# A change to a kernel

A Trainium2 kernel in Tile. Each change is traced through the code before it is run; then its result is given, and at the end why.

## The inputs

From the reference program:

~~~python
D_MODEL = 1024
BATCH = 1
SEQ = 1024
DEPTH = 2
PLE_DIM = 256
N_EVEN = (DEPTH + 1) // 2
N_ODD = DEPTH // 2
A_WIDTH = D_MODEL // 2
A_GROUPS = 4
A_GROUP_DIM = A_WIDTH // A_GROUPS
A_CHUNK = 128
B_HEADS = 4
B_HEAD_DIM = (D_MODEL // 2) // B_HEADS
B_WIDTH = B_HEADS * B_HEAD_DIM
B_CONV = 4
B_CHUNK = 64
C_HEADS = 8
C_HEAD_DIM = D_MODEL // (2 * C_HEADS)
C_VALUE_DIM = 2 * C_HEAD_DIM
Q_BLOCK = 128
D_FF = 4 * D_MODEL
EVEN_IN = 2 * A_WIDTH + 4 * B_WIDTH + 2 * B_HEADS
NORM_EPS = 1e-6
RES_SCALE = 0.5
kernel_name = 'hybrid_gmlp_gdn_diffattn_trunk'
_drawn_inputs = setup_inputs
def setup_inputs(seed: int = 0) -> dict:
    key = jax.random.key(seed)
    ks = jax.random.split(key, 32)
    f32 = jnp.float32
    def normal(k, shape, scale):
        return jax.random.normal(k, shape, f32) * scale
    def gain(k, shape):
        return 1.0 + 0.1 * jax.random.normal(k, shape, f32)
    dt = jnp.exp(jax.random.uniform(ks[9], (N_EVEN, B_HEADS), f32,
                                    minval=math.log(1e-3), maxval=math.log(1e-1)))
    return {
        'x': normal(ks[0], (BATCH, SEQ, D_MODEL), 1.0),
        'p': normal(ks[1], (DEPTH, BATCH, SEQ, PLE_DIM), 1.0),
        'ln_mix_e': gain(ks[2], (N_EVEN, D_MODEL)),
        'w_in_e': normal(ks[3], (N_EVEN, D_MODEL, EVEN_IN), D_MODEL ** -0.5),
        'gmlp_v_gain': gain(ks[4], (N_EVEN, A_WIDTH)),
        'gmlp_ws': normal(ks[5], (N_EVEN, A_GROUPS, A_CHUNK, A_CHUNK), A_CHUNK ** -0.5),
        'gmlp_bs': gain(ks[6], (N_EVEN, A_GROUPS, A_CHUNK)),
        'gdn_conv': normal(ks[7], (N_EVEN, B_CONV, 3 * B_WIDTH), B_CONV ** -0.5),
        'gdn_a_log': jnp.log(jax.random.uniform(ks[8], (N_EVEN, B_HEADS), f32, minval=1.0, maxval=16.0)),
        'gdn_dt_bias': dt + jnp.log(-jnp.expm1(-dt)),
        'gdn_out_gain': gain(ks[10], (N_EVEN, B_HEAD_DIM)),
        'w_out_e': normal(ks[11], (N_EVEN, A_WIDTH + B_WIDTH, D_MODEL), (A_WIDTH + B_WIDTH) ** -0.5 * RES_SCALE),
        'ln_mix_o': gain(ks[12], (N_ODD, D_MODEL)),
        'w_qkv_o': normal(ks[13], (N_ODD, D_MODEL, 3 * C_HEADS * C_VALUE_DIM), D_MODEL ** -0.5),
        'attn_q_gain': gain(ks[14], (N_ODD, C_HEAD_DIM)),
        'attn_k_gain': gain(ks[15], (N_ODD, C_HEAD_DIM)),
        'diff_lambda': normal(ks[16], (N_ODD, 4, C_HEAD_DIM), 0.1),
        'attn_sub_gain': gain(ks[17], (N_ODD, C_VALUE_DIM)),
        'w_out_o': normal(ks[18], (N_ODD, C_HEADS * C_VALUE_DIM, D_MODEL), (C_HEADS * C_VALUE_DIM) ** -0.5 * RES_SCALE),
        'ln_mlp': gain(ks[19], (DEPTH, D_MODEL)),
        'w_mlp1': normal(ks[20], (DEPTH, D_MODEL, D_FF), D_MODEL ** -0.5),
        'w_mlp2': normal(ks[21], (DEPTH, D_FF, D_MODEL), D_FF ** -0.5 * RES_SCALE),
        'ln_ple': gain(ks[22], (DEPTH, D_MODEL)),
        'w_ple_gate': normal(ks[23], (DEPTH, D_MODEL, D_MODEL), D_MODEL ** -0.5),
        'w_ple_proj': normal(ks[24], (DEPTH, PLE_DIM, D_MODEL), PLE_DIM ** -0.5 * RES_SCALE),
    }
def setup_inputs(seed=0):
    import zlib
    import numpy as np
    out = dict(_drawn_inputs(seed))
    spreads = {}
    factors = {'gmlp_v_gain': 3.496,
     'attn_q_gain': 3.067,
     'attn_k_gain': 3.262,
     'ln_ple': 5.002,
     'diff_lambda': 3.143}
    for name, (base, spread) in spreads.items():
        noise = np.random.default_rng([zlib.crc32(name.encode()), seed]).standard_normal(out[name].shape)
        drawn = base * np.exp(spread * noise) if base else spread * noise
        out[name] = __import__('jax').numpy.asarray(drawn.astype(out[name].dtype))
    for name, factor in factors.items():
        out[name] = (out[name] * factor).astype(out[name].dtype)
    return out
~~~

## The kernel

This version passes the check below. Parts that the changes do not touch are left out, as marked.

~~~python
import contextlib
import functools
import itertools
import math
from contextlib import ExitStack
import concourse.bass as bass
import concourse.tile as tile
from concourse import mybir
from concourse.masks import make_identity
F32 = mybir.dt.float32
F32R = mybir.dt.float32r
AF = mybir.ActivationFunctionType
# ... lines 13 to 16 left out
P = 128
D = 1024
S = 1024
KT = D // P
NT = S // P
# ... lines 22 to 41 left out
class Ordered:
# ... lines 43 to 46 left out
    def start(self, lag):
        self.lag, self.last, self.before = lag, None, [None] * lag
        self.floor = None
    def slot(self):
        self.before.append(self.last)
    def behind(self, inst, mark):
        self.tc.add_manual_dep(inst.ins, mark, mybir.DependencyInfo(mybir.DependencyClass.NoSync, mybir.DependencyReason.DATA), reason="order of issue")
    def _next(self, inst):
        self.mark = inst.ins.name
        if self.floor:
            self.behind(inst, self.floor)
# ... lines 58 to 61 left out
        elif self.before[-self.lag] is not None:
            self.behind(inst, self.before[-self.lag].name)
    def matmul(self, *a, **k):
        self._next(self.engine.matmul(*a, **k))
    def transpose(self, *a, **k):
        self._next(self.engine.transpose(*a, **k))
class Weight:
# ... lines 69 to 71 left out
        self.tiles = []
        self.pieces = -(-nk // per)
    def split(self, upto=None):
        while len(self.tiles) < min(upto or self.pieces, self.pieces):
            if len(self.raws) == len(self.tiles):
                self.load()
            self.tiles.append(self.T.parts(self.raws[len(self.tiles)], self.lo_engine))
    def load(self):
        ks = slice(len(self.raws) * self.per, min(self.nk, (len(self.raws) + 1) * self.per))
        raw = self.T.raw(ks.stop - ks.start, self.m)
        for ap, c in self.srcs:
            self.T.nc.sync.dma_start(raw[:, :, c : c + ap.shape[1]], ap.rearrange("(k p) m -> p k m", p=P)[:, ks])
        self.raws.append(raw)
    def at(self, k, cols=slice(None)):
# ... lines 86 to 89 left out
class Trunk:
    def __init__(self, tc, ctx):
# ... lines 92 to 95 left out
        self.hp = ctx.enter_context(tc.tile_pool(name="hs", bufs=1))
        ctx.enter_context(tc.tile_pool(name="gap", bufs=1)).tile([P, 8], F32, name="gap")
        self.tp = ctx.enter_context(tc.tile_pool(name="tmp", bufs=TB))
        self.sp = ctx.enter_context(tc.tile_pool(name="small", bufs=2))
        self.rp = ctx.enter_context(tc.tile_pool(name="region", bufs=1))
        self.ps = ctx.enter_context(tc.tile_pool(name="ps", bufs=2, space=PSUM))
        self.wide = ("mm",)
        self.dp = ctx.enter_context(tc.tile_pool(name="dram", bufs=1, space=DRAM))
# ... lines 104 to 114 left out
        self.hs = [None, None]
    def nm(self, s):
        self.n += 1
        return f"{s}_{self.n}"
# ... lines 119 to 121 left out
    def slot(self, tag, shape, dt=F32, name="s"):
        return self.rp.tile(shape, dt, tag=tag, name=self.nm(name))
    def aux(self, shape, tag, name):
        return self.ps.tile(shape, F32, tag=tag, name=self.nm(name))
# ... lines 126 to 128 left out
    def aux_ps(self):
        return self.aux([P, HT], "aux", "aux")
    def raw(self, n, m):
        return self.wp.tile([P, n, m], F32, tag="raw", name=self.nm("raw"), bufs=RB)
    def parts(self, raw, lo_engine):
        hi, lo = (self.wp.tile(list(raw.shape), F32R, tag="w", name=self.nm("w"), bufs=WB) for _ in range(2))
# ... lines 135 to 161 left out
    def mm3(self, ps, a, b, first, last, more=False):
        mm = functools.partial(self.pe.matmul, skip_group_check=more)
        mm(ps, lhsT=a[0], rhs=b[0], start=first, stop=False)
        mm(ps, lhsT=a[0], rhs=b[1], start=False, stop=False)
        mm(ps, lhsT=a[1], rhs=b[0], start=False, stop=last)
    def new_hs(self):
        self.hs_new = [[None] * KT, [None] * KT]
        self.sqs = [None, None]
# ... lines 170 to 172 left out
    def split(self, src, hi, lo, lo_engine=None):
        inst = self.nc.scalar.copy(hi, src)
        mark = self.casts.pop(0) if self.casts else None
        if mark:
            self.pe.behind(inst, mark)
        inst = (lo_engine or self.nc.vector).tensor_tensor(lo, src, f32(hi), ALU.subtract)
        if self.first_lo:
            self.pe.behind(inst, self.first_lo)
            self.first_lo = None
        self.split_mark = inst.ins.name
        return hi, lo
    def put_h(self, k, half, h, gain):
        nc = self.nc
        hi, lo = self.hs_parts(half, k)
        self.hi_mark = nc.scalar.activation(hi, h, AF.Copy, scale=gain).ins.name
        nc.vector.scalar_tensor_tensor(lo, h, gain, f32(hi), ALU.mult, ALU.subtract)
        self.hs_new[half][k] = (hi, lo)
    def add_square(self, half, h):
        nc = self.nc
        if self.sqs[half] is None:
            self.sqs[half] = self.sp.tile([P, HT], F32, tag=f"sqs{half}", name=self.nm("sqs"), bufs=1)
            nc.scalar.activation(self.sqs[half], h, AF.Square)
        else:
            sq = self.tmp()
            nc.scalar.activation(sq, h, AF.Square)
            nc.vector.tensor_tensor(self.sqs[half], self.sqs[half], sq, ALU.add)
    def take_hs(self, half, ms=None, rows=True, far=False):
        self.r[half], self.rb[half] = self.rms(half, self.sqs[half], ms, rows, far)
        self.hs[half] = self.hs_new[half]
    def rms(self, half, sqs, ms=None, rows=True, far=False):
        nc = self.nc
        if ms is None:
            pt = self.aux_ps()
            for t in range(4):
                self.pe.matmul(pt[:, t : t + 1], lhsT=sqs[:, t * P : (t + 1) * P], rhs=self.ones[:, 0:1], start=True, stop=True)
            ms = self.sp.tile([P, 4], F32, tag="ms", name=self.nm("ms"))
            nc.vector.tensor_scalar(ms, pt[:, 0:4], 1.0 / D, EPS, ALU.mult, ALU.add)
        r = self.sp.tile([P, 4], F32, tag=f"r{half}", name=self.nm("r"))
        nc.gpsimd.tensor_tensor(r, ms, self.mhalf[:, 0:4], ALU.pow)
        rb = None
        if rows and far:
            d = self.dp.tile([4, P], F32, name=self.nm("rd"))
            nc.sync.dma_start(d.rearrange("t p -> p t"), r)
            rb = self.sp.tile([P, HT], F32, tag=f"rb{half}", name=self.nm("rb"), bufs=1)
            nc.sync.dma_start(rb, d.rearrange("t p -> (t p)").partition_broadcast(P))
        elif rows:
            pb = self.aux_ps()
            for t in range(4):
                self.pe.matmul(pb[:, t * P : (t + 1) * P], lhsT=r[:, t : t + 1].to_broadcast([P, P]), rhs=self.ident, start=True, stop=True)
            rb = self.sp.tile([P, HT], F32, tag=f"rb{half}", name=self.nm("rb"), bufs=1)
            nc.scalar.copy(rb, pb)
        return r, rb
    def mlp(self, x, x_tags, gain, w1, w2, gain_next, h_dram, p, last):
        nc = self.nc
        NCH = 8
        x11, x21, x12, x22 = x[0][0:4], x[0][4:], x[1][0:4], x[1][4:]
        b11, b21 = self.hs_new[0][0:4], self.hs_new[0][4:]
# ... lines 230 to 235 left out
        def operands():
            t3 = []
            for k in range(4):
# ... lines 239 to 241 left out
                t3.append(self.split(x12[k], *self.hs_parts(1, k)))
            t2 = large(("A4", "A5"))
# ... lines 244 to 257 left out
        gd = [[self.dp.tile([2, P, HT], F32, name=self.nm("gd")) for _ in range(NCH)] for _ in range(7)]
# ... lines 259 to 261 left out
        def block(c, r, k):
            out = []
            for i in range(2):
                out.append(self.raw(2, 256))
# ... lines 266 to 268 left out
        def product(raws, b, ps=None):
            a = [self.parts(raw, nc.vector) for raw in raws]
            new = not ps
            ps = ps or [self.mm_ps() for _ in range(2)]
            for i in range(2):
                for k in range(4):
                    self.mm3(ps[i], [y[:, k % 2, i * P : (i + 1) * P] for y in a[k // 2]], b[k], new and k == 0, k == 3, not new)
                marks.append(self.pe.mark)
# ... lines 277 to 313 left out
        def work():
            g12, g21, g22 = (tiles((f"c{8 + 2 * i}", f"c{9 + 2 * i}"), "g") for i in range(3))
            v, g2 = ([self.sp.tile([P, HT], F32, tag=f"{n}{h}", name=self.nm("v"), bufs=1) for n in ("sqs", "rb")] for h in range(2))
# ... lines 317 to 322 left out
        def combine(c, g11, g12, g21, g22, g2):
            for i in range(2):
                tt(g2[i], g11[i], g12[i], ALU.add)
            save(6, c, g2)
            for i in range(2):
                tt(g22[i], g22[i], g2[i], ALU.subtract)
                tt(g21[i], g21[i], g2[i], ALU.subtract)
            save(4, c, g22)
            save(5, c, g21)
# ... lines 332 to 336 left out
        def rest(c):
# ... lines 338 to 360 left out
            combine(c, g11, g12, g21, g22, g2)
# ... lines 362 to 369 left out
        def chained(c):
# ... lines 371 to 394 left out
            combine(c, g11, g12, g21, g22, g2)
        away = {c: self.dp.tile([4, P, HT], F32, name=self.nm("away")) for c in (2, 3, 4)}
        front(0)
        self.pe.floor = marks[0]
        self.rb[1] = self.rms(1, self.sqs_last)[1]
        self.pe.floor = None
# ... lines 401 to 415 left out
        accs = [self.slot(f"A{i}", [P, 4, HT], F32, "acc") for i in range(4)]
# ... lines 417 to 449 left out
        def product2(n, ps, new=False, beside={}):
            for kt in range(NK):
# ... lines 452 to 464 left out
                marks.append(self.pe.mark)
        def add(m0, h, ps, done=lambda m, h: None):
# ... lines 467 to 477 left out
        x, y = ([self.mm_ps() for _ in range(4)] for _ in range(2))
# ... lines 479 to 490 left out
        y = [self.mm_ps() for _ in range(4)]
        rms = {6: lambda: self.take_hs(0, rows=not last, far=True)}
        if last:
            product2(4, y, True)
            add(4, 1, y, put)
            x = [self.mm_ps() for _ in range(4)]
            product2(2, x, True, rms)
            self.mlp_mark = self.pe.mark
            add(0, 1, x, square)
        else:
            product2(2, y, True)
            add(0, 1, y, put)
            product2(4, x, False, rms)
            self.mlp_mark = self.pe.mark
            add(4, 1, x, put)
        self.hs[1] = self.hs_new[1]
        return acc, pT
    def split_p(self, p):
        nc = self.nc
        hi = self.slot("A4", [P, 2, S], F32R, "phi")
        lo = self.slot("A5", [P, 2, S], F32R, "plo")
# ... lines 512 to 524 left out
        raw = self.tmp().rearrange("p (k m) -> p k m", k=2)
# ... lines 526 to 531 left out
    def ple(self, pT, acc, wg, wpj, gain_next, h_dram):
        nc = self.nc
        gates = []
        def close():
            h, m, ps = gates.pop(0)
            pp = self.aux_ps()
# ... lines 538 to 544 left out
            nc.vector.scalar_tensor_tensor(acc[m][h], t2, 0.5, acc[m][h], ALU.mult, ALU.add)
            nc.sync.dma_start(h_dram[m, :, h * HT : (h + 1) * HT], acc[m][h])
            self.add_square(h, acc[m][h])
        hs, rb, sqs = list(self.hs), list(self.rb), self.sqs[1]
        self.new_hs()
        for h in range(2):
            for j in range(4):
                w = self.weight(wg[:, j * 256 : (j + 1) * 256], KT, 256)
                for ml in range(2):
                    m = 2 * j + ml
                    ps = self.mm_ps()
                    for k in range(KT):
                        self.mm3(ps, w.at(k, slice(ml * P, (ml + 1) * P)), hs[h][k], k == 0, k == KT - 1)
                    n = KT * h + m
                    if n == 0:
                        wq = [self.weight_p(wpj, i) for i in range(4)]
                    if n == 2:
                        rb[1] = self.rms(1, sqs, far=True)[1]
                    while len(gates) > (n < 3):
                        close()
                    gates.append((h, m, ps))
# ... lines 566 to 572 stand in the diff
        R = range(4)
        a11, a12, a22 = self.hs[0][0:4], self.hs[0][4:], self.hs[1][4:]
        v_dram = self.dp.tile([NT, P, D], F32, name="v_dram")
        def tt(out, a, b, op):
            nc.vector.tensor_tensor(out, a, b, op)
            return out
        def raw(j, l, k):
            t = self.raw(1, HT)
            c0 = 2 * D + l * HT
            nc.sync.dma_start(t[:, 0], w_qkv[(4 * j + k) * P : (4 * j + k + 1) * P, c0 : c0 + HT])
            return t[:, 0]
        def ring():
            return self.wp.tile([P, 1, HT], F32R, tag="w", name=self.nm("w"), bufs=WB)[:, 0]
        def right(make):
            return [self.split(make(k), ring(), ring()) for k in R]
        def place(tag):
            if tag[0] == "A":
                t = self.slot(tag, [P, 4, HT], F32R, "s")
                return [t[:, k] for k in R]
            return [self.slot(f"c{k}", [P, HT], F32R, "s") for k in R]
        def left(tags, ts):
# ... lines 594 to 598 left out
        def banks():
            return [self.mm_ps() for _ in R]
        def product(ps, a, b, new=False):
# ... lines 602 to 607 left out
        def store(i, l, q, t):
            nc.sync.dma_start(v_dram[4 * i + q, :, l * HT : (l + 1) * HT], t)
        def close(i, l, ps, plus=None):
            for q in R:
                t = self.tmp()
                f = r[i][:, q : q + 1]
                if plus is None:
                    nc.scalar.activation(t, ps[q], AF.Copy, scale=f)
                else:
                    nc.vector.scalar_tensor_tensor(t, ps[q], f, plus[q], ALU.mult, ALU.add)
                store(i, l, q, t)
        b11 = right(lambda k: raw(0, 0, k))
        t1 = [self.slot(f"c{8 + k}", [P, HT], F32, "t1") for k in R]
        t2 = [self.slot(f"c{4 + k}", [P, HT], F32, "t2") for k in R]
        for k in R:
            tt(t1[k], raw(0, 1, k), raw(0, 0, k), ALU.subtract)
        x, y = banks(), banks()
        u = [self.slot(t, [P, HT], F32, "u") for t in ("c12", "c13", "d0")]
        u.append(self.sp.tile([P, HT], F32, tag="rb0", name=self.nm("u"), bufs=1))
        product(x, a11, b11, True)
        copies(u, x, 0)
        b21 = right(lambda k: raw(1, 0, k))
        for k in R:
# ... lines 631 to 636 stand in the diff
        s1, s2, s3, s4 = ([acc[m + k][h] for k in R] for m, h in ((4, 1), (0, 0), (0, 1), (4, 0)))
        for k in R:
            scaled(s3[k], k, 0, s3[k], ALU.subtract)
            scaled(s2[k], k, 0, s1[k], ALU.subtract)
        for k in R:
            scaled(s4[k], 4 + k, 0, s2[k], ALU.add)
        s2s = left(("A4", "A5"), s2)
        t2s = right(lambda k: t2[k])
        product(x, s2s, t2s)
        copies(u, x, 0)
        s1s = left(("A0", "c"), s1)
        t1s = right(lambda k: t1[k])
        t = [self.slot(f"c{8 + k}", [P, HT], F32, "t") for k in R]
        product(y, s1s, t1s, True)
        copies(t, y, 1)
        def make_t3(k):
            b = raw(1, 1, k)
            return tt(b, b, raw(0, 1, k), ALU.subtract)
        s3s = left(("A4", "A5"), s3)
        t3s = right(make_t3)
        product(x, s3s, t3s)
        close(1, 1, x, t)
        s4s = left(("A3", "A2"), s4)
        b22 = right(lambda k: raw(1, 1, k))
        product(y, s4s, b22)
        close(0, 1, y, u)
        t4s = right(lambda k: tt(t2[k], t2[k], raw(1, 0, k), ALU.add))
        product(x, a22, t4s)
        close(1, 0, x)
        return v_dram
    def ple_out(self, pT, acc, gain, wg, wpj, out):
        nc = self.nc
        o = out.rearrange("(t p) f -> p t f", p=P)
        rh = self.sp.tile([P, NT], F32, tag="rh", name=self.nm("rh"))
        nc.vector.tensor_scalar(rh[:, 0:4], self.r[0], 0.5, None, ALU.mult)
        a11, a12, a22 = self.hs[0][0:4], self.hs[0][4:], self.hs[1][4:]
# ... lines 673 to 683 left out
        def right(n, make):
            b = []
            for k in R:
# ... lines 687 to 689 left out
                else:
                    hi, lo = (self.wp.tile([P, 1, HT], F32R, tag="w", name=self.nm("w"), bufs=WB)[:, 0] for _ in range(2))
                b.append(self.split(src, hi, lo))
# ... lines 693 to 695 left out
        def weight_p(l):
            ws = []
            for k in range(2):
# ... lines 699 to 705 left out
                ws.append(self.split(t[:, 0], hi, lo))
            return ws
        def product(q, a, b, ps=None):
            new = ps is None
# ... lines 710 to 713 left out
        def projected(i, q, wp, cols=slice(0, HT)):
            pp = self.aux_ps()
# ... lines 716 to 725 left out
        def gate(i, q, ps, plus, cols=slice(0, HT)):
            y = self.tmp()
            if plus is not None:
# ... lines 729 to 732 left out
        def put(i, l, q, y, pp, pt, cols=slice(0, HT)):
# ... lines 734 to 743 left out
        u.append(self.sp.tile([P, HT], F32, tag="sqs0", name=self.nm("u"), bufs=1))
        for q in range(3):
            nc.scalar.copy(u[q], pss[q])
        r = self.rms(1, self.sqs[1], rows=False)[0]
        nc.vector.tensor_scalar(rh[:, 4:8], r, 0.5, None, ALU.mult)
        u.append(self.sp.tile([P, HT], F32, tag="sqs1", name=self.nm("u"), bufs=1))
# ... lines 750 to 771 left out
        for q in R:
            ps = product(q, a22, t4s)
            w.append(self.slot(f"c{8 + q}", [P, HT], F32, "w"))
# ... lines 775 to 801 left out
        for q in R:
            pss.append(product(q, s1s, t1s))
# ... lines 804 to 810 left out
        self.pe.floor = self.pe.mark
        pt = transposed(0, 1, 3)
        for y, cols in zip(ys, halves):
            put(0, 1, 3, y, projected(0, 3, wp, cols), pt, cols)
        self.pe.floor = None
    def idle(self, n):
        for _ in range(n):
            self.pe.matmul(self.unread, lhsT=self.ident, rhs=self.ident, start=True, stop=True)
    def load_x(self, rows, half, gain, h_dram, first_gain=None):
# ... lines 820 to 826 left out
        def squares(i, u):
            for t in (2 * u, 2 * u + 1):
                inst = nc.scalar.activation(junk[:, t % 2], rows[t][:, i * HT : (i + 1) * HT], AF.Square, accum_out=ss[:, i, t : t + 1])
# ... lines 830 to 832 left out
        def turn(k, ps, ts):
            for t in ts:
                self.pe.transpose(ps[:, t * P : (t + 1) * P], rows[t][:, k * P : (k + 1) * P], self.ident)
# ... lines 836 to 838 left out
        if not half:
            early = [bank(0), bank(1)]
            for ts, n in ((range(2), WAIT[0]), (range(2, 4), WAIT[1])):
                for k in range(2):
                    turn(k, early[k], ts)
                self.pe.floor = self.pe.mark
                if first_gain:
                    first_gain()
                    self.pe.floor = self.pe.mark
                    first_gain = None
                self.idle(n)
                self.pe.floor = self.pe.mark
        for k in range(KT):
            if early:
                ps = early.pop(0)
            else:
# ... lines 855 to 858 left out
                self.pe.floor = None
            self.put_h(k, half, ps, gain[:, k : k + 1])
            his.append(self.hi_mark)
            if not half and k in (1, 3, 5):
                self.casts.append(self.hi_mark)
            late.append((k, ps))
# ... lines 865 to 869 left out
        with contextlib.nullcontext() if half else self.tc.high_priority(EARLY):
            for i in range(0 if half else 4):
                squares(i // 2, i % 2)
            ms = self.sp.tile([P, 4], F32, tag="ms", name=self.nm("ms"))
            nc.vector.tensor_tensor(ms, ss[:, 0], ss[:, 1], ALU.add)
            nc.vector.tensor_scalar(ms, ms, 1.0 / D, EPS, ALU.mult, ALU.add)
            self.take_hs(half, ms, far=half == 1)
# ... lines 877 to 879 left out
    def attn_consts(self, q_gain, k_gain, lam, sub_gain, lam_init):
# ... lines 881 to 886 left out
        for hd in range(8):
            nc.vector.tensor_scalar(qg[:, hd : hd + 1], qg[:, 7:8], 2.0 ** (hd + 1), None, ALU.mult)
# ... lines 889 to 905 left out
    def attention(self, w_qkv, v_dram, w_out, gain_next, h_dram):
        nc = self.nc
        NB = NT
        hs, r = list(self.hs), list(self.r)
        self.mixed = [[None] * KT, [None] * KT]
        al = self.slot("B", [P, S], F32, "al")
        inst = nc.gpsimd.iota(al, pattern=[[1, S]], base=-(S - P), channel_multiplier=-1, allow_small_or_imprecise_dtypes=True)
        self.pe.behind(inst, self.mlp_mark)
        nc.gpsimd.affine_select(al, al, pattern=[[-1, S]], base=S - P, channel_multiplier=1, compare_op=ALU.is_ge, fill=-1.0e30)
        e2 = self.sp.tile([P, NT], F32, tag="rh", name="e2")
# ... lines 916 to 922 left out
        def proj(label, srcs, t2s, evac):
            def units(w):
                for t2 in t2s:
                    ps = self.mm_ps()
                    for i in range(2):
                        h, c = tok(2 * t2 + i)
                        for k in range(KT):
                            self.mm3(ps[:, 256 * i : 256 * (i + 1)], [x[:, c] for x in hs[h][k]], w.at(k), k == 0, k == KT - 1)
# ... lines 931 to 935 left out
        def proj_qk(hd, qk):
            def evac(t2, ps):
                if not qk:
                    qk.append([self.slot(f"c{2 * (hd % 2) + i}", [P, 4, P], F32, "q") for i in range(2)])
                    qk.append([self.slot(f"c{4 + i}", [P, 4, P], F32, "k") for i in range(2)])
                sq = self.tmp()
                nc.scalar.activation(sq, ps, AF.Square)
                ss = self.sp.tile([P, 2, 4], F32, tag="ss", name=self.nm("ss"))
                nc.vector.tensor_reduce(ss, sq.rearrange("p (t g d) -> p t g d", t=2, g=4), AX.X, ALU.add)
                nc.gpsimd.tensor_tensor(ss, ss, e2[:, 2 * t2 : 2 * t2 + 2].unsqueeze(2).to_broadcast([P, 2, 4]), ALU.add)
                f = self.sp.tile([P, 8], F32, tag="ssf", name=self.nm("ssf"))
                nc.gpsimd.tensor_tensor(f, ss.rearrange("p t g -> p (t g)"), self.mhalf[:, 0:8], ALU.pow)
                def scale():
                    for i in range(2):
                        nc.vector.tensor_tensor(
                            qk[i][t2 // 2][:, 2 * (t2 % 2) : 2 * (t2 % 2) + 2, :].rearrange("p t (g d) -> p t g d", d=64),
                            ps.rearrange("p (t i g d) -> p t i g d", t=2, i=2, d=64)[:, :, i],
                            f.rearrange("p (t i g) -> p t i g", t=2, i=2)[:, :, i].unsqueeze(3).to_broadcast([P, 2, 2, 64]), ALU.mult)
                return scale
            return proj(f"qk{hd}", [w_qkv[:, i * D + hd * P : i * D + (hd + 1) * P] for i in range(2)], range(4), evac)
        half = (slice(0, 64), slice(64, P))
# ... lines 957 to 965 stand in the diff
        def begin(hd):
            qk = qks[hd]
            ks = self.slot(f"A{2 + hd % 2}", [P, 2, S], F32R, "ks")
            def put_k(hf):
                pt = self.aux([P, HT], "tr", "tr")
                for t in range(4):
                    self.pe.transpose(pt[:, t * P : (t + 1) * P], qk[1][hf][:, t, :], self.ident)
                for r in range(2):
                    own, other = half[r], half[1 - r]
                    dst = ks[:, r, hf * HT : (hf + 1) * HT]
                    nc.scalar.activation(dst[own], pt[own], AF.Copy, scale=self.kg[own])
                    nc.vector.scalar_tensor_tensor(dst[other], pt[own], self.kg[own], f32(dst[own]), ALU.mult, ALU.subtract)
            def put_q(b2):
                pt = self.aux([P, HT], "tr", "tr")
                for i in range(2):
                    self.pe.transpose(pt[:, i * P : (i + 1) * P], qk[0][b2 // 2][:, 2 * (b2 % 2) + i, :], self.ident)
                qh = self.slot(f"c{11 + b2 % 2}", [P, 2, 2 * P], F32R, "qh")
                ql = qlow[b2 % 2]
                for r in range(2):
                    own, other = half[r], half[1 - r]
                    g = self.qg[own, hd : hd + 1]
                    nc.scalar.activation(qh[own, r], pt[own, 0 : 2 * P], AF.Copy, scale=g)
                    nc.scalar.activation(qh[other, r], pt[own, 0 : 2 * P], AF.Copy, scale=g)
                    nc.vector.scalar_tensor_tensor(ql[own, r], pt[own, 0 : 2 * P], g, f32(qh[own, r]), ALU.mult, ALU.subtract)
                return qh, ql
            put_k(0)
            heads[hd] = [ks, put_k, put_q, put_q(0)]
        class Block:
# ... lines 994 to 1000 stand in the diff
                        self.sp.tile([P, NB], F32, tag="osq", name=self.nm("osq"))]
                me.sums, me.osq = heads[hd][4:6]
                me.nm = self.sp.tile([P, 2, 2], F32, tag="nm", name=self.nm("nm"))
            def logits(me, r):
                hd, b, n, nm, lg = me.hd, me.b, me.n, me.nm, me.lg[r]
                ks, _, _, (qh, ql) = heads[hd][:4]
                qs = slice((b % 2) * P, (b % 2 + 1) * P)
                nch = (n + HT - 1) // HT
                u0 = (NB - 1 - b) * P
                for c in range(nch):
                    k0, k1 = c * HT, min(n, (c + 1) * HT)
                    ps = self.aux([P, HT], next(qk_tag), "qk")
                    self.pe.matmul(ps[:, : k1 - k0], lhsT=qh[:, r, qs], rhs=ks[:, r, k0:k1], start=True, stop=False)
                    self.pe.matmul(ps[:, : k1 - k0], lhsT=ql[:, r, qs], rhs=ks[:, r, k0:k1], start=False, stop=True)
                    nc.vector.tensor_tensor_reduce(
                        out=lg[:, k0:k1], in0=ps[:, : k1 - k0], in1=al[:, u0 + k0 : u0 + k1], scale=-0.5 ** (hd + 1),
                        scalar=3.0e38 if c == 0 else nm[:, r, 0:1], op0=ALU.add, op1=ALU.min, accum_out=nm[:, r, c : c + 1])
                nc.scalar.activation(lg[:, :n], lg[:, :n], AF.Exp, bias=nm[:, r, nch - 1 : nch], scale=-1.0, accum_out=me.sums[:, b, r : r + 1])
            def combine(me):
                b, n, sums = me.b, me.n, me.sums
                rs = self.sp.tile([P, 1], F32, tag="rs", name=self.nm("rs"))
                nc.vector.reciprocal(rs, sums[:, b, 1:2])
                nc.vector.scalar_tensor_tensor(rs, sums[:, b, 0:1], self.nlam, rs, ALU.mult, ALU.mult)
                nc.vector.scalar_tensor_tensor(me.lg[0][:, :n], me.lg[1][:, :n], rs, me.lg[0][:, :n], ALU.mult, ALU.add)
            def transpose(me):
                me.aT = []
                for c in range((me.n + HT - 1) // HT):
                    k0, k1 = 4 * c, min(me.b + 1, 4 * c + 4)
                    pt = self.aux([P, HT], "tr", "tr")
                    for k in range(k0, k1):
                        self.pe.transpose(pt[:, (k - k0) * P : (k - k0 + 1) * P], me.lg[0][:, k * P : (k + 1) * P], self.ident)
                    me.aT.append(self.slot(next(aT_tag), [P, HT], F32, "aT"))
                    nc.scalar.copy(me.aT[c][:, : (k1 - k0) * P], pt[:, : (k1 - k0) * P])
            def value(me):
# ... lines 1035 to 1044 stand in the diff
                if b % 4 < 3:
                    return
                hf, osq = b // 4, me.osq
                bs = slice(4 * hf, 4 * hf + 4)
                c0 = self.sp.tile([P, 4], F32, tag="c0", name=self.nm("c0"))
                nc.vector.reciprocal(c0, me.sums[:, bs, 0])
                nc.vector.tensor_tensor(osq[:, bs], osq[:, bs], c0, ALU.mult)
                nc.vector.tensor_tensor(osq[:, bs], osq[:, bs], c0, ALU.mult)
                nc.vector.tensor_scalar(osq[:, bs], osq[:, bs], 1.0 / P, EPS, ALU.mult, ALU.add)
                f = self.sp.tile([P, 4], F32, tag="of", name=self.nm("of"))
                nc.gpsimd.tensor_tensor(f, osq[:, bs], self.mhalf[:, 0:4], ALU.pow)
                nc.gpsimd.tensor_tensor(f, f, c0, ALU.mult)
                nc.gpsimd.tensor_tensor(o[hf], o[hf], f.unsqueeze(2).to_broadcast([P, 4, P]), ALU.mult)
                if hd < 7:
                    waiting.append((me.g, hd, hf))
        def put_o(hd, hf, o):
            away = hd < 7
            pt = self.aux([P, HT], "tr", "tr")
            for t in range(4):
                self.pe.transpose(pt[:, t * P : (t + 1) * P], o[:, t, :], self.ident)
            if away:
                u = self.slot(f"c{6 + hf}", [P, HT], F32, "ou")
                hi, lo = [self.tp.tile([P, HT], F32R, tag="t", name=self.nm("o" + n)) for n in ("hi", "lo")]
                nc.scalar.activation(u, pt, AF.Copy, scale=self.sg)
                nc.scalar.copy(hi, u)
                nc.gpsimd.tensor_tensor(lo, u, f32(hi), ALU.subtract)
                nc.sync.dma_start(o_dram[hd, hf, 0], f32(hi))
                nc.sync.dma_start(o_dram[hd, hf, 1], f32(lo))
                return
            hi, lo = parts(hf, hd)
            nc.scalar.activation(hi, pt, AF.Copy, scale=self.sg)
            nc.vector.scalar_tensor_tensor(lo, pt, self.sg, f32(hi), ALU.mult, ALU.subtract)
        def parts(hf, i):
            self.mixed[hf][i] = [self.hp.tile([P, HT], F32R, tag=f"{n}{hf}{i}", name=self.nm("o" + n)) for n in ("hi", "lo")]
            return self.mixed[hf][i]
        def fetch_o(hf, i):
# ... lines 1081 to 1090 stand in the diff
        values(0)
        values(1)
        begin(0)
        marks = [(0, 0), *MARKS]
        state = [0, 0]
        def pump():
            i = state[0] = state[0] + 1
            for (i0, u0), (i1, u1) in zip(marks, marks[1:]):
                if i0 < i <= i1:
                    want = u0 + (u1 - u0) * (i - i0) / (i1 - i0)
                    while state[1] < want:
                        next(fill)
                        state[1] += 1
            if i > TAIL and (state[1] < NQK or i % 4):
                next(tail, None)
        def tails():
            while state[1] < NQK - 8:
                yield
            for i in range(KA[0]):
                fetch_o(0, i)
            while state[1] < NQK:
                yield
            later = iter(range(KA[1]))
            for n, _ in enumerate(self.mix_part(0, KA[0], w_out, h_dram)):
                if n % 4 == 0:
                    for i in itertools.islice(later, 1):
                        fetch_o(1, i)
                yield
            for i in later:
                fetch_o(1, i)
            yield from self.mix_part(1, KA[1], w_out, h_dram)
# ... lines 1122 to 1135 stand in the diff
            if g > 1:
                blocks[g - 2].transpose()
            pump()
            if g < 8 * NB:
# ... lines 1140 to 1145 stand in the diff
            pump()
            if waiting and waiting[0][0] <= g - (4):
                _, i, hf = waiting.pop(0)
                put_o(i, hf, os[i][hf])
            if g < 8 * NB:
                if b % 2 and b < NB - 1:
                    heads[hd][3] = q
                if b == 6 + (hd == 6) and hd < 7:
                    begin(hd + 1)
        for _ in tail:
            pass
        for hf in range(2):
            for i in range(KA[hf], 7):
                fetch_o(hf, i)
        put_o(7, 0, os[7][0])
        put_o(7, 1, os[7][1])
    def mix_part(self, h, n, w_out, h_dram):
        nc = self.nc
        cols = slice(h * HT, (h + 1) * HT)
        res = []
        def load():
            if len(res) < KT:
                res.append(self.slot(f"c{len(res) % (4 if h else 2)}", [P, HT], F32, "res"))
# ... lines 1169 to 1181 left out
    def mix_out(self, h, acc, w_out, h_dram, gain_next, k0=0, late=0):
# ... lines 1183 to 1190 left out
        for m, i in order:
# ... lines 1192 to 1200 left out
            if h == 1 and k0 and (m, i) == (5, 0):
                self.pe.floor = self.rb_mark
            self.mm3(ps, w.at(k, slice(ml * P, (ml + 1) * P)), self.mixed[h][k0 + k], i == 0, i == n - 1)
            self.pe.floor = None
# ... lines 1205 to 1213 left out
        self.sqs_last = self.sqs[h]
        if h == 0:
            self.rb[0] = self.rms(0, self.sqs[0], far=not k0)[1]
            self.rb_mark = self.pe.mark
            def norm(mark=None):
                lows = []
                for m in range(KT):
# ... lines 1221 to 1224 left out
                    elif mark:
                        self.pe.behind(inst, mark)
                    hi, lo = self.hs_new[0][m] = self.hs_parts(0, m)
                    nc.scalar.copy(hi, a)
                    lows.append(nc.vector.tensor_tensor(lo, a, f32(hi), ALU.subtract).ins.name)
# ... lines 1230 to 1237 left out
    def even_mix(self, first, rows_of_rest, rest_of_x, w_in, ws, bs, conv, a_log, dt_bias, v_gain, o_gain, masks, w_out, gain_next, h_dram):
        nc = self.nc
        NC = NT
        G = 4
        HD = 128
# ... lines 1243 to 1257 left out
        hs, r, rb = self.hs, self.r, self.rb
        hs_first = self.hs_new[0]
# ... lines 1260 to 1262 left out
        aux = self.aux
# ... lines 1264 to 1289 left out
        def gates():
# ... lines 1291 to 1302 left out
            for i, ms in enumerate(((U,), (V,), (U, V))):
                for m in ms:
                    self.pe.matmul(pg[:, i], lhsT=m, rhs=flat(g), start=m is ms[0], stop=m is ms[-1])
# ... lines 1306 to 1328 left out
        def proj_qkv(i, j, hfs):
            def units(w):
                for hf in hfs:
                    if (i, hf) not in qkv:
                        qkv[i, hf] = self.slot(f"A{i + 3 * hf}", [P, G, HT], F32, "qkv")
                    first = (i, hf, j) == (1, 0, 0)
                    pss = [self.mm_ps() for _ in range(2)] if first else []
# ... lines 1336 to 1339 left out
                    for ml in range(2):
                        m = i * 4 + j * 2 + ml
                        ps = pss[ml] if first else self.mm_ps()
                        for k in range(0 if first else KT):
                            self.mm3(ps, w.at(k, slice(ml * P, (ml + 1) * P)), hs[hf][k], k == 0, k == KT - 1)
# ... lines 1345 to 1365 left out
        def proj_tok(label, w, t2, done):
            wide = w.m > 256
            ps = [] if wide else [self.mm_ps()]
            for i in range(2):
                t = 2 * t2 + i
                c = slice((t % 4) * P, (t % 4 + 1) * P)
                if wide:
                    ps.append(self.mm_ps())
                o = ps[i][:, 0:264] if wide else ps[0][:, 256 * i : 256 * (i + 1)]
                for k in range(KT):
                    self.mm3(o, [x[:, c] for x in hs[t // 4][k]], w.at(k), k == 0, k == KT - 1)
# ... lines 1377 to 1397 left out
        uv_dram = self.dp.tile([2, NT, P, 512], F32, name="uv_dram")
# ... lines 1399 to 1403 left out
        def proj_uv(col, j):
# ... lines 1405 to 1416 left out
            def with_gates(w):
                yield from beside(units(w), gating, 2, 0 if j else 20)
                if j:
                    for _ in gating:
# ... lines 1421 to 1424 left out
        def norm_v(hf):
            assert len(closed if hf else valued) >= 4
            gv = guv[1, hf] = self.slot(("A2", "A0")[hf], [P, 4, 512], F32, "guv")
# ... lines 1428 to 1451 left out
        def load_u(hf):
            assert len(closed) >= 4
            gu = guv[0, hf] = self.slot(("A1", "A2")[hf], [P, 4, 512], F32, "guv")
            h1 = (256, 512)[hf]
            nc.sync.dma_start(gu[:, :, 0:h1], uv_dram[0, 4 * hf : 4 * hf + 4, :, 0:h1].rearrange("t p f -> p t f"))
        def gate(hf, hs):
            gu, gv = guv[0, hf], guv[1, hf]
            for t in range(4):
                ps = aux([P, G, HD], "aux", "pgm")
                for i in hs:
                    self.pe.matmul(ps[:, i], lhsT=wT[:, i], rhs=gv[:, t, i * HD : (i + 1) * HD], start=True, stop=True)
                for i in hs:
# ... lines 1464 to 1466 left out
            for i in hs:
# ... lines 1468 to 1504 left out
        def blocks(d, u, rows, cols, n=slice(None)):
            return d[u, n, rows, cols].rearrange("n i j -> i n j")
# ... lines 1507 to 1568 left out
        def solve():
# ... lines 1570 to 1574 left out
            for u, p in itertools.product(range(2), range(2)):
                nc.sync.dma_start(ay[p][quad[u][1]], blocks(am_dram, u, slice(64 * p + 32, 64 * p + 64), slice(64 * p, 64 * p + 32)))
            xt = self.slot("A0", [P, 2, 16, 64], F32, "xts")
            nc.gpsimd.memset(xt.rearrange("p a n j -> p (a n j)"), 0.0)
            for u in range(2):
                nc.sync.dma_start(blocks(xt_dram, u, low[1], low[0]), xt[low[u], 0])
            a64 = [self.slot(n, [P, 8, 64], F32, "a64") for n in ("c1", "c6")]
            for i, u in itertools.product(range(2), range(2)):
                nc.sync.dma_start(a64[i][low[u]], blocks(am_dram, u, low[1], low[0], slice(8 * i, 8 * i + 8)))
# ... lines 1584 to 1586 left out
            for j in range(1, 31):
# ... lines 1588 to 1591 left out
                if j % 3 == 1:
                    self.pe.behind(inst, self.pe.mark)
# ... lines 1594 to 1601 left out
        def merge():
# ... lines 1603 to 1606 left out
            def product(*a, **k):
                nonlocal last
                self.pe.floor = last
                self.pe.matmul(*a, start=True, stop=True, **k)
                self.pe.floor = None
            py = [aux([P, 16, 32], "tr", "py") for _ in range(2)]
            for p in (1, 0):
# ... lines 1614 to 1622 left out
                last = self.pe.mark
# ... lines 1624 to 1632 left out
            for p in range(2):
# ... lines 1634 to 1637 left out
                last = self.pe.mark
# ... lines 1639 to 1642 left out
                for u in range(2):
                    nc.sync.dma_start(blocks(xt_dram, u, low[p], low[p]), xt[low[u], p])
# ... lines 1645 to 1651 left out
            last = self.pe.mark
            yield
            z = flat(d).rearrange("p (i n j) -> p i n j", i=2, j=64)
            for i in (1, 0):
# ... lines 1656 to 1658 left out
                last = self.pe.mark
                (nc.vector.tensor_copy if i else nc.scalar.copy)(z[:, i], pz)
                for u in range(2):
                    nc.sync.dma_start(blocks(xt_dram, u, low[0], low[1], slice(8 * i, 8 * i + 8)), z[low[u], i])
# ... lines 1663 to 1695 left out
        def step(c, st):
# ... lines 1697 to 1702 left out
            po = aux([P, G, HD], "sc", "po1")
            for h in range(G):
                self.pe.matmul(po[:, h], lhsT=q[:, h], rhs=st[:, h], start=True, stop=True)
            o = q
            nc.vector.tensor_tensor(o, po, bc(ec[:, c], HD), ALU.mult)
# ... lines 1708 to 1713 left out
            valued.append(c)
            yield
            if c < NC - 1:
# ... lines 1717 to 1722 left out
                states.append(st2)
            po = aux([P, G, HD], "sc", "po2")
            for h in range(G):
                self.pe.matmul(po[:, h], lhsT=qk[:, h], rhs=vn[:, h], start=True, stop=True)
            nc.vector.tensor_tensor(o, o, po, ALU.add)
            outs.append((c, o, vn, rq))
            yield
        def emit_out(c, o, vn, rq):
# ... lines 1731 to 1745 left out
            closed.append(c)
        def mixing():
            t = []
            def acc(m):
                if m % 4 == 0 and len(t) == m // 4:
                    t.append(self.slot(("A1", "A0")[m // 4], [P, 4, HT], F32, "acc"))
# ... lines 1752 to 1755 left out
            for _ in side:
# ... lines 1757 to 1785 left out
        for _ in rest_of_x:
# ... lines 1787 to 1794 left out
        def run(g, slot=True):
# ... lines 1796 to 1806 left out
        def chunk(st, front, n, parts=SLOTS):
            gens = dict(s=st, p=front)
            for what, units in zip(parts, share(n, len(parts))):
                for g in what:
                    run(gens[g], False)
                    self.pe.floor = self.pe.mark
                self.pe.floor = None
# ... lines 1814 to 1818 left out
        ring = self.slot("A0", [P, 4, G, P], F32, "ring")
# ... lines 1820 to 1848 left out
        for _ in fill:
            pass
        for _ in put_b(1):
            pass
def trunk(tc, x, p, ln_mix_e, w_in_e, gmlp_v_gain, gmlp_ws, gmlp_bs, gdn_conv, gdn_a_log, gdn_dt_bias, gdn_out_gain,
          w_out_e, ln_mix_o, w_qkv_o, attn_q_gain, attn_k_gain, diff_lambda, attn_sub_gain, w_out_o, ln_mlp, w_mlp1,
          w_mlp2, ln_ple, w_ple_gate, w_ple_proj, masks, out):
    with ExitStack() as ctx:
        T = Trunk(tc, ctx)
        nc = tc.nc
        h_dram = T.dp.tile([KT, P, S], F32, name="h_dram")
        xs = x[0].rearrange("(h u t p) f -> h u p t f", h=2, u=2, p=P)
        def rows(half, behind_first=None):
            tiles = [T.slot(("A1", "A2", "A4", "A5")[2 * half + u], [P, 2, D], F32, "x") for u in range(2)]
# ... lines 1863 to 1879 left out
        x0 = rows(0, lambda: nc.scalar.dma_start(vr[0:8, 0:P], ln_mix_e[0].rearrange("(k p) -> k p", p=P)))
# ... lines 1881 to 1888 left out
        for _ in T.load_x(x0, 0, gain[0], h_dram, first_gain):
            pass
        x1 = []
        def rows_of_rest():
            x1.extend(rows(1))
# ... lines 1894 to 1900 left out
            pt = T.aux_ps()
# ... lines 1902 to 1906 left out
        for layer in range(2):
            T.wide = ("mm", "tr")
            accs = [None] * 4
            def acc_of(m, h):
                i = 2 * h + m // 4
                if accs[i] is None:
                    accs[i] = T.slot(f"A{i}", [P, 4, HT], F32, "acc")
                return accs[i][:, m % 4]
            if layer:
                T.new_hs()
                for _ in T.mix_out(0, lambda m: acc_of(m, 0), w_out_o[0], h_dram, gain[4], KA[0]):
                    pass
            for _ in T.mix_out(1, lambda m: acc_of(m, 1), (w_out_e, w_out_o)[layer][0], h_dram, gain[3 * layer + 1], KA[1] * layer):
# ... lines 1920 to 1922 left out
            acc, pT = T.mlp(x, (("A0", "A1") if layer else ("A1", "A0"), ("A2", "A3")), gain[3 * layer + 1], w_mlp1[layer], w_mlp2[layer], gain[3 * layer + 2], h_dram, p[layer, 0], layer == 1)
# ... lines 1924 to 1929 left out
            v_dram = T.values(acc, gain[3], w_qkv_o[0])
            T.wide = ("mm",)
            T.attention(w_qkv_o[0], v_dram, w_out_o[0], gain[4], h_dram)
# ... lines 1933 to 1944 left out
def kernel(**inputs):
# ... lines 1946 to 1952 left out
    for name in _INS + ['masks']:
        a = _np.ascontiguousarray(inputs[name]) if name != 'masks' else _masks()
        arrays[f"in_{name}_dram"] = a
        args.append(nc.dram_tensor(f"in_{name}_dram", a.shape, _mybir.dt.from_np(a.dtype), kind="ExternalInput").ap())
    for i, (shape, dtype) in enumerate(_OUTS):
        dt = _mybir.dt.from_np(_np.dtype(dtype))
        args.append(nc.dram_tensor(f"out_{i}_dram", shape, dt, kind="ExternalOutput").ap())
# ... lines 1960 to 1963 left out
~~~

## The check

Each version is built for the chip and then run in the instruction-level simulator with its race detector on. The run must end, and the outputs must be finite and agree with the reference within bounds. A version can fail by a data race, a semaphore race, a deadlock, NaN or inf, wrong values, a read of memory that it has not written, or a refusal by the build. The simulator fills memory that was never written with NaN and refuses most reads of bytes that still belong to an earlier tile. Tile gives a tile its slot at its first write; tiles of one tag take their slots in the order in which the code first writes them, while other ready work may be reordered; a deadlock over slots is found when the kernel is built.

## Change 1, to the kernel above

~~~diff
--- before.py
+++ after.py
@@ -566,7 +566,9 @@
             close()
             for m in range(KT):
                 self.put_h(m, h, acc[m][h], gain_next[:, m : m + 1])
-            self.take_hs(h, rows=False)
+            if h == 0:
+                self.take_hs(0, rows=False)
+        self.hs[1] = self.hs_new[1]
     def values(self, acc, gain, w_qkv):
         nc = self.nc
         r = self.r
@@ -631,6 +633,9 @@
             tt(t2[k], t1[k], raw(1, 1, k), ALU.subtract)
         product(y, a12, b21, True)
         close(0, 0, y, u)
+        self.pe.floor = self.pe.mark
+        self.take_hs(1, rows=False)
+        self.pe.floor = None
         for k in R:
             nc.scalar.activation(acc[k][1], acc[k][1], AF.Copy, scale=gain[:, k : k + 1])
             scaled(acc[4 + k][1], 4 + k, 1, acc[k][1], ALU.add)
@@ -957,9 +962,8 @@
         qlow = [self.slot(t, [P, 2, 2 * P], F32R, "ql") for t in ("c13", "d0")]
         for t in qlow:
             nc.vector.memset(f32(t), 0.0)
-        lgs = [self.slot(f"A{4 + i}", [P, 2, S], F32, "lg") for i in range(2)]
-        lg0 = [lgs[0][:, 0], lgs[0][:, 1], lgs[1][:, 0]]
-        lg1 = lgs[1][:, 1]
+        lgs = [self.slot(t, [P, 2, S], F32, "lg") for t in ("A4", "A5", "A1")]
+        lg0, lg1 = ([x[:, r] for x in lgs] for r in range(2))
         qk_tag = itertools.cycle(("aux", "sc", "aux"))
         aT_tag = itertools.cycle(("c8", "c9", "c10"))
         heads = {}
@@ -994,7 +998,7 @@
             def __init__(me, hd, b):
                 me.hd, me.b, me.g = hd, b, len(blocks)
                 me.n = (b + 1) * P
-                me.lg = [lg0[len(blocks) % 3], lg1]
+                me.lg = [lg0[len(blocks) % 3], lg1[len(blocks) % 3]]
                 if b == 0:
                     heads[hd] += [
                         self.sp.tile([P, NB, 2], F32, tag="sums", name=self.nm("sums")),
@@ -1035,10 +1039,10 @@
                 hd, b = me.hd, me.b
                 if b % 4 == 0:
                     os[hd].append(self.slot(f"c{6 + b // 4}", [P, 4, P], F32, "o"))
-                o, v = os[hd], vs[hd // 2]
+                o, v = os[hd], vs[:, hd % 2]
                 po = self.aux([P, P], "sc", "po")
                 for k in range(b + 1):
-                    self.pe.matmul(po, lhsT=me.aT[k // 4][:, (k % 4) * P : (k % 4 + 1) * P], rhs=v[:, k, (hd % 2) * P : (hd % 2 + 1) * P], start=k == 0, stop=k == b)
+                    self.pe.matmul(po, lhsT=me.aT[k // 4][:, (k % 4) * P : (k % 4 + 1) * P], rhs=v[:, k], start=k == 0, stop=k == b)
                 nc.vector.tensor_copy(o[b // 4][:, b % 4, :], po)
                 sq = self.tmp(P)
                 nc.scalar.activation(sq, po, AF.Square, accum_out=me.osq[:, b : b + 1])
@@ -1081,10 +1085,10 @@
             for j, t in enumerate(parts(hf, i)):
                 nc.sync.dma_start(f32(t), o_dram[i, hf, j])
         waiting = []
-        qks, vs, os = [[] for _ in range(8)], [], [[] for _ in range(8)]
-        def values(pr):
-            vs.append(self.slot(f"A{pr % 2}", [P, NT, 256], F32, "v"))
-            nc.sync.dma_start(vs[pr], v_dram[:, :, pr * 256 : (pr + 1) * 256].rearrange("t p f -> p t f"))
+        qks, os = [[] for _ in range(8)], [[] for _ in range(8)]
+        vs = self.slot("A0", [P, 2, NT, P], F32, "v")
+        def values(hd):
+            nc.sync.dma_start(vs[:, hd % 2], v_dram[:, :, hd * P : (hd + 1) * P].rearrange("t p f -> p t f"))
         fill = self.stream([proj_qk(hd, qks[hd]) for hd in range(8)])
         for _ in range(16):
             next(fill)
@@ -1122,14 +1126,12 @@
         tail = tails()
         blocks = []
         for g in range(8 * NB + 2):
-            if g in (2 * NB + 2, 4 * NB + 2):
-                values(g // (2 * NB) + 1)
+            if g % NB == 2 and 0 < g // NB < 7:
+                values(g // NB + 1)
             if g < 8 * NB:
                 hd, b = divmod(g, NB)
                 blocks.append(Block(hd, b))
                 blocks[g].logits(0)
-            if 0 < g <= 8 * NB:
-                blocks[g - 1].combine()
             pump()
             if g < 8 * NB and b % 2 and b < NB - 1:
                 q = heads[hd][2]((b + 1) // 2)
@@ -1140,6 +1142,8 @@
                 if b == 3 - (hd < 7):
                     heads[hd][1](1)
                 blocks[g].logits(1)
+            if 0 < g <= 8 * NB:
+                blocks[g - 1].combine()
             pump()
             if g > 1:
                 blocks[g - 2].value()
~~~

### Trace

Step 1. The diff in order.
- `ple`: `take_hs(1)` leaves the loop. Only `self.hs[1] = self.hs_new[1]` stays after it.
- `values`: after `close(0, 0, y, u)` comes a floored `self.take_hs(1, rows=False)`. It touches PSUM tag `aux`, small tags `ms` and `r1`, and reads `sqs1`.
- `attention`: three logit tiles in A4, A5, A1, each `[P, 2, S]`. `lg1` becomes a list of three.
- `Block.__init__`: `lg1[len(blocks) % 3]`.
- `value`: `v = vs[:, hd % 2]`, rhs `v[:, k]`.
- `values(hd)` inner: one tile `vs` in A0, `[P, 2, NT, P]`, loaded one head at a time.
- Main loop: reload at `g % NB == 2`, and `combine` of block g-1 moved behind `logits(1)` of block g.

Step 2. Are the names read by `values` still set? `a22 = self.hs[1][4:]` reads the list that the new last line of `ple` assigns. `r = self.r` is taken before the late `take_hs(1)`, but `take_hs` does `self.r[half], self.rb[half] = ...`, which stores into the same list, so `r[1]` is the new tile for later calls. The first use of index 1 is `close(1, 1, x, t)`, behind the call in code. The names hold.

Step 3. Is `sqs[1]` intact at the late read? It lives in tag `sqs1`, bufs 1. The printed part of the outer `values` takes `rb0` for its fourth `u`, not `sqs1`. `rows=False` gives `rb = None`, so no rb tile is made. The squares survive.

Step 4. What does the moved call need in PSUM? With `ms=None`, `rms` executes `pt = self.aux_ps()`, a `[P, HT]` fp32 tile of tag `aux`: 512 x 4 = 2048 bytes, one bank. Four matmuls write columns 0 to 3 and a `tensor_scalar` reads them. The pool is `tile_pool(name="ps", bufs=2, space=PSUM)`. Printed tags are `mm`, `aux`, `sc` and `tr`. `self.aux` passes no bufs override, so `aux`, `sc` and `tr` hold two banks each, six in all. The Trainium skill's PSUM page gives 8 banks of 2 KiB per partition, so `mm` has two and nothing is left.

Step 5. Which banks are held at the call? `x, y = banks(), banks()` makes eight `mm_ps()` tiles. Each is read against a `[P, HT]` fp32 temporary, so each fills a bank. `x` is first written by `product(x, a11, b11, True)` and is accumulated later by `product(x, s2s, t2s)`, without `new`, so its contents must stay. `y` is written by `product(y, a12, b21, True)` between these. Thus all eight tiles are resident at once in the passing version. The body of `mm_ps` and the `T.wide` value used here are left out, but eight resident full-bank tiles in a memory of eight banks must include both `aux` slots.

Step 6. Might `y` count as free after `close(0, 0, y, u)`? The same Python tiles return in `product(y, s1s, t1s, True)` and `product(y, s4s, b22)`, last read by `close(0, 1, y, u)`. A slot is released behind all accessors of its tile, so `start=True` on a later product does not free it. `x` is last read by `close(1, 0, x)`. So `pt` needs the end of one of those tiles.

Step 7. Could the scheduler run the rest ahead and free a bank before `pt`? For an `x` tile: `close(1, 1, x, t)` scales by `r[1]`, which comes from `pow` on `ms`, which comes from `pt`. That is a closed cycle. For a `y` tile: `close(0, 1, y, u)` uses `r[0]`, which is available, so a cycle needs another edge. Each `close` writes `t = self.tmp()`, one ring tag; first writes go in code order. The four temporaries of `close(1, 1, ...)` come before those of `close(0, 1, ...)` and cannot be written before `r[1]` exists. Hence `pt` waits for the slot of y, that for `close(0, 1)`, that for `close(1, 1)`'s temporaries, that for `r[1]`, that for `pt`. Both routes close on themselves.

Step 8. Why did the earlier position work? In `ple` each `pp = self.aux_ps()` is short-lived: the queue `gates` is drained by `close()` before `take_hs`, so an `aux` bank came free by itself. The floor around the new call only orders PE issue and releases no slot.

Step 9. Attention, value buffer. `vs` takes 2 x 8 x 128 x 4 = 8192 bytes, as do the other A-slot tiles. First reload: g = 10 loads head 2 into half 0. Head 0's last block, 7, had `value()` at g = 9. Middle: g = 26 loads head 4 into half 0, with head 2's block 23 consumed at g = 25. Last: g = 50 loads head 7 into half 1, with head 5's block 47 consumed at g = 49. At g = 58, `g // NB` is 7 and nothing loads. All eight heads are loaded before use.

Step 10. Logit buffers. Block g writes pair g % 3, last used by block g-3, whose `transpose` ran at g-1. The moved `combine` of g-1 still precedes its transpose at g+1; at g = 64 block 63 is combined, and transposed at 65. `nm` and `sums` have two slots, enough for blocks g and g-1. Both rows of a pair are `[P, S]`, as `lg[:, :n]` requires. A1 waits for its previous tile in the ordinary way.

Step 11. Weighing. The attention changes hold up. The moved RMS asks for a ninth bank while eight are live, and every path that would free one passes through its own result. This does not hang on timing: no order satisfies it, and the slot allocation meets it at build, before any value is computed. The forecast is a deadlock over PSUM slots. The residual doubt lies in the unprinted `mm_ps`.

Verdict before the run: it deadlocks (chance of passing: 6 in 100).

### Result

The version deadlocked.

~~~text
DeadlockException: Deadlock detected!
Tile aux_2536_12437 (needed by I-12438, InstMatmult from kernel.py::65) is waiting for a slot of tag 'aux' of pool 'ps' (bufs=2); all of that tag's slots are held by mm_2505_12278, mm_2509_12282.
Tile ql_2623_12928 (needed by I-12930, InstMemset from kernel.py::964) is waiting for a slot of tag 'c13' of pool 'region' (bufs=1); all of that tag's slots are held by u_2513_12286.
Tile ql_2624_12929 (needed by I-12931, InstMemset from kernel.py::964) is waiting for a slot of tag 'd0' of pool 'region' (bufs=1); all of that tag's slots are held by u_2514_12287.
Tile raw_2682_13271 (needed by I-13272, InstDMACopy from kernel.py::83) is waiting for a slot of tag 'raw' of pool 'w' (bufs=8); all of that tag's slots are held by raw_2629_12936, raw_2632_12943, raw_2635_12950, raw_2638_12957, raw_2642_12977, raw_2653_13046, raw_2660_13111, raw_2667_13176.
Tile w_2613_12846 (needed by I-12848, InstTensorCopy from kernel.py::174) is waiting for a slot of tag 'w' of pool 'w' (bufs=12); all of that tag's slots are held by w_2591_12747, w_2592_12748, w_2594_12753, w_2595_12754, w_2597_12759, w_2598_12760, w_2600_12765, w_2601_12766, w_2607_12832, w_2608_12833, w_2610_12839, w_2611_12840.
If the tiles on a line above must be live at the same time, raise bufs= for their tag or give some of them another tag.
  line 1964, in kernel: with _tile.TileContext(nc, schedule_with_timeline_sim=True) as tc:
~~~

## Trying a fix

Steps 5 to 7 found this: aux_2536 is `pt`, and mm_2505 and mm_2509, likely `x[1]` and `y[1]`, hold both `aux` slots. The other lines follow from it. This repair writes `pt` while `y` is unwritten, so the call goes before `product(y, a12, b21, True)`.

~~~diff
--- before.py
+++ after.py
@@ -632,9 +632,9 @@
         for k in R:
             tt(t2[k], t1[k], raw(1, 1, k), ALU.subtract)
-        product(y, a12, b21, True)
-        close(0, 0, y, u)
         self.pe.floor = self.pe.mark
         self.take_hs(1, rows=False)
         self.pe.floor = None
+        product(y, a12, b21, True)
+        close(0, 0, y, u)
         for k in R:
             nc.scalar.activation(acc[k][1], acc[k][1], AF.Copy, scale=gain[:, k : k + 1])
~~~

Only the four `x` banks are live at the new place. `pt` takes the free `aux` slot, and its four matmuls and `tensor_scalar` need nothing from `y`, so the slot returns for the `y` tile. `sqs1` is still intact and `r[1]` precedes `close(1, 1, x, t)`. The remaining risk is a fault in the attention changes that the build had not reached: the new A1 use, the halves of `vs`, or the later `combine`. Their recounts hold. Chance of passing: 87 in 100.

The patched version passed the check.

The run confirms that the slot cycle is gone, and that the attention changes pass together with the repair; the patched version was not run on a chip. The patch cures the fault and gives up part of the delay: the call now precedes `product(y, a12, b21, True)`. Which tiles fall on `aux`, and that the other message lines follow from it, rest partly on left-out lines. No run tested the floor or any attention hunk alone.

## Why change 1 failed

The rule that decides the case is one of slot allocation, and the message agrees with it: a PSUM slot is freed only after the last access of the tile in it, and `start=True` on a later product frees nothing. Tiles of one tag take their slots in the order of their first writes. In the passing kernel the call stood in `ple`, before the banks of `x` and `y` were taken.

On a chip. The build stops while the instructions are being ordered, so no program exists and nothing reaches a chip.

The trace in hindsight. Step 7 decided it, on the counts of steps 4 to 6. Step 2 is likely false in one sentence, that the first use of index 1 is `close(1, 1, x, t)`: `copies(t, y, 1)` comes earlier and, though its body is left out, likely reads `r[1]`. It is still behind the moved call, in the patched version too, so the finding that the names hold stands. If so, step 7 missed this more direct edge for `y`.

The first result settles the open doubt about `mm_ps` as far as `aux` goes: tiles named mm hold both of its slots. It also confirms that the deadlock is found at build. Step 7's route through `y` rested on the left-out body of `tmp`, that is on its temporaries sharing one tag, and the message does not name the temporaries. The attention findings of steps 9 and 10 recount correctly, and the patched version keeps those changes.

To carry over. When a call that allocates a PSUM tile is moved into a stretch where other tiles stay live, count the resident banks over all tags that can serve them. Then check whether the last reader of each holder depends on the result of the moved call.
